# A change to a kernel

A Trainium2 kernel in raw Bass. Each change is traced through the code before it is run; then its result is given, and at the end why.

## The inputs

From the reference program:

~~~python
D_MODEL = 1024
BATCH = 1
SEQ = 1024
DEPTH = 1
D_MIX = D_MODEL
D_A = D_MIX // 2
D_B = D_MIX - D_A
HEAD_DIM = 64
N_GROUPS_A = D_A // HEAD_DIM
N_GROUPS_B = D_B // HEAD_DIM
K_SHORT = 3
K_CONFORMER = 31
K_FFN = 3
D_FF = 2816
D_IN = 3 * D_A + 2 * D_B
RMS_EPS = 1e-6
LN_EPS = 1e-5
DEPTH_2 = 2
N_A = DEPTH_2 // 2
N_B = DEPTH_2 - N_A
EXPAND = 2
A_WIDTH = EXPAND * D_MODEL
POOL_WINDOWS = (2, 4, 8, 16)
N_POOL_GROUPS = len(POOL_WINDOWS)
GROUP_WIDTH = A_WIDTH // N_POOL_GROUPS
N_HEADS = D_MODEL // HEAD_DIM
N_KV_HEADS = max(1, N_HEADS // 8)
GQA_GROUPS = N_HEADS // N_KV_HEADS
B_WIDTH = N_HEADS * HEAD_DIM
WINDOW = 128
BLOCK = 128
N_BUCKETS = 32
MAX_DISTANCE = 128
EPS = 1e-6
NEG_INF = -1e30
_drawn_inputs = setup_inputs
def setup_inputs(seed=0):
    out = dict(first_inputs(seed))
    for name, value in second_inputs(seed + 1).items():
        if name != "x":
            out[name + "_2"] = value
    return out
def setup_inputs(seed=0):
    import zlib
    import numpy as np
    out = dict(_drawn_inputs(seed))
    spreads = {}
    factors = {'conv_b_b': 4.085,
     'ln_b_b': 7.492,
     'norm_g_2': 4.152,
     'ada_b_2': 3.799,
     'a_scale_2': 3.038,
     'kv_norm_g_2': 8.0,
     'kv_ada_b_2': 8.0,
     'b_sinks_2': 64.0,
     'rel_bias_2': 3.25}
    for name, (base, spread) in spreads.items():
        noise = np.random.default_rng([zlib.crc32(name.encode()), seed]).standard_normal(out[name].shape)
        drawn = base * np.exp(spread * noise) if base else spread * noise
        out[name] = __import__('jax').numpy.asarray(drawn.astype(out[name].dtype))
    for name, factor in factors.items():
        out[name] = (out[name] * factor).astype(out[name].dtype)
    return out
~~~

## The kernel

This version passes the check below. Parts that the changes do not touch are left out, as marked.

~~~python
import math
from contextlib import ExitStack
import concourse.bass as bass
from concourse import mybir
P = 128
D = 1024
S = 1024
HALF = S // 2
KT = D // P
DM = 512
MT = DM // P
DFF = 2816
FT = DFF // P
TAPS = 31
POOL_WINDOWS = (2, 4, 8, 16)
GROUPS = len(POOL_WINDOWS)
HEADS, HD = 16, 64
BLOCK = 128
# ... lines 19 to 33 left out
PAIR_PLACES = ([n % 3 for n in range(14)]
               + [2] + [0, 1, 2] * 10 + [0, 1]
               + [0, 1, 2, 0, 1, 2, 1] * GROUPS)
SLAB_PLACE = [2 * p + h for p in PAIR_PLACES for h in (0, 1)]
# ... lines 38 to 40 left out
FFN_SLAB, POOL_SLAB, ATT_SLAB = 28, 94, 150
FFN_LOOPS = 10
ADA_FIRST = NADA - 6 * FFN_LOOPS
OUT_TILE = 16 + 24
FFN_TILE = OUT_TILE + 4 * 16
# ... lines 46 to 48 left out
Z_TILE = Q_TILE + 16
def slab_ends():
    ends, t = [], 0
    def products(slabs, crossed=True):
# ... lines 53 to 86 left out
def refill_after(g, per=0, times=1):
    need = []
    for i in range(times):
        at = g + (per[0] * i if per else 0)
        older = [o for o in range(at) if SLAB_PLACE[o] == SLAB_PLACE[at]]
        need.append((SLAB_END[older[-1]] if older else 0) - (per[1] * i if per else 0))
    return max(need)
# ... lines 94 to 98 left out
def build(nc, x_in, vec_in, slab_in, ada_in, c_in, rel_in, sink_in, row_scratch, skew_scratch, out):
# ... lines 100 to 102 left out
    with root:
        def sb(scope, name, shape, dt=f32):
            return scope.enter_context(nc.sbuf_tensor(name, shape, dt))
        def sem(name):
            return root.enter_context(nc.semaphore(name))
        X = sb(root, "stream", [P, KT, S])
        HH = sb(root, "norm_hi", [P, KT, S], f32r)
        HL = sb(root, "norm_lo", [P, KT, S], f32r)
        WH = [sb(root, f"w_hi{n}", [P, 1024], f32r) for n in range(6)]
        WL = [sb(root, f"w_lo{n}", [P, 1024], f32r) for n in range(6)]
        RAW = [sb(root, f"w_raw{n}", [P, 1024]) for n in range(2)]
        vec = sb(root, "vec", [P, NVEC])
        ones = sb(root, "ones", [P, P])
# ... lines 116 to 128 left out
        with ExitStack() as s:
            MYH = [sb(s, f"mix_y_hi{n}", [P, 2, S], f32r) for n in range(2)]
            MYL = [sb(s, f"mix_y_lo{n}", [P, 2, S], f32r) for n in range(2)]
            UB = [sb(s, f"glu{n}", [P, 1056]) for n in range(5)]
            rel = sb(s, "rel", [HEADS, BUCKETS])
            by_distance = sb(s, "by_distance", [HEADS, RLEN])
        with ExitStack() as s:
            FYH = sb(s, "ffn_y_hi", [P, 2, S], f32r)
            FYL = sb(s, "ffn_y_lo", [P, 2, S], f32r)
            ADA = sb(s, "ada_raw", [P, 6, 1024])
# ... lines 139 to 148 left out
        with ExitStack() as s:
            Q = sb(s, "q_then_o", [P, KT, S])
            KD = [sb(s, f"keys{n}", [P, S]) for n in range(2)]
# ... lines 152 to 155 left out
            AYH = sb(s, "att_y_hi", [P, 2, S], f32r)
            AYL = sb(s, "att_y_lo", [P, 2, S], f32r)
            AZ = sb(s, "att_gate", [P, 2, S])
        V = [w[:, :].rearrange("p (b c) -> p b c", b=NB) for w in (WH[2], WL[2])]
        PT = [w[:, :].rearrange("p (k h q) -> p k (h q)", k=2, h=4) for w in (WH[3], WL[3])]
# ... lines 161 to 166 stand in the diff
        setup_done = sem("setup_done")
        distance_done, rows_out, skew_out = (sem(n) for n in ("distance_done", "rows_out", "skew_out"))
        bias_ready = [sem(f"bias_ready{n}") for n in range(4)]
        raw_ready = [sem(f"raw_ready{n}") for n in range(2)]
        w_hi_done, slab_ready = sem("w_hi_done"), sem("slab_ready")
# ... lines 172 to 177 stand in the diff
        gained_square, gained_sum, sums_joined = (sem(n) for n in ("gained_square", "gained_sum", "sums_joined"))
        norm_done, hi_done, lo_done = sem("norm_done"), sem("hi_done"), sem("lo_done")
        stream_normed, pool_normed, stream_gained = sem("stream_normed"), sem("pool_normed"), sem("stream_gained")
        glu_done, conv_done, first_tap = sem("glu_done"), sem("conv_done"), sem("first_tap")
        prod_done, my_done, my_hi, my_lo = sem("prod_done"), sem("my_done"), sem("my_hi"), sem("my_lo")
        ln_sum, ln_centred, ln_square, ln_added, ln_var, ln_root, ln_rstd, ln_scaled, ln_silu = (
            sem(n) for n in ("ln_sum", "ln_centred", "ln_square", "ln_added", "ln_var", "ln_root", "ln_rstd",
                             "ln_scaled", "ln_silu"))
        f_conv, f_silu, f_mul, f_hi, f_lo = (sem(n) for n in ("f_conv", "f_silu", "f_mul", "f_hi", "f_lo"))
        c_loaded, c_ready, ada_loaded, ada_summed, ada_read = (
            sem(n) for n in ("c_loaded", "c_ready", "ada_loaded", "ada_summed", "ada_read"))
        gains_done = sem("gains_done")
        p_done, p_hi, p_lo, gy_hi, gy_lo = (sem(n) for n in ("p_done", "p_hi", "p_lo", "gy_hi", "gy_lo"))
        v_turned, v_hi, v_split, ident_zero, ident_done = (
            sem(n) for n in ("v_turned", "v_hi", "v_split", "ident_zero", "ident_done"))
        scored, biased, gap_done, exp_done, inv_done, normed, turned, turned_hi, turned_split, mixed, o_read = (
            sem(n) for n in ("scored", "biased", "gap_done", "exp_done", "inv_done", "normed", "turned",
                             "turned_hi", "turned_split", "mixed", "o_read"))
        az_done, ay_hi, ay_lo, out_done = sem("az_done"), sem("ay_hi"), sem("ay_lo"), sem("out_done")
        def hs(half):
            return slice(HALF * half, HALF * half + HALF)
        def body(t, half=None):
            return t[:, 16:16 + S] if half is None else t[:, 16 + HALF * half:16 + HALF * half + HALF]
        def slot(n):
            return body(T[(n % 4) // 2], n % 2)
# ... lines 203 to 213 stand in the diff
            return 1 if (u % 16) // 2 == 0 else 0
        def chunks(u, chunk=0):
            return sum(2 - first_chunk(w) for w in range(u)) + max(0, chunk - first_chunk(u))
        def sum_place(n, half):
            return SUM_PLAIN[:, hs(half)] if n == FIN1 else body(T[2], half)
        def piece(n, m):
            return body(T[1], m % 2) if n != ATT and m < 8 else slot(m)
        def gain(n, k):
            if n == MIX:
                return v("mix_g", k)
            if n == FFN:
# ... lines 225 to 229 left out
            at = KT * {POOL: 0, KV: 1, ATT: 2}[n] + k
            return gains[:, at:at + 1]
        def shift(n, k):
            if n not in (POOL, KV, ATT):
                return None
            at = {POOL: SHIFT0, KV: SHIFTKV, ATT: SHIFT1}[n] + k
# ... lines 236 to 238 left out
        def _(sp):
# ... lines 240 to 247 left out
            with sp.Fori(1, NSLAB // 2) as i:
                for n in range(2):
                    sp.wait_ge(slab_ready, 2 * i + n - 1)
                    sp.dma_start(RAW[n][:, :], slab_in[2 * i + n, :, :]).then_inc(raw_ready[n], 16)
            if NSLAB % 2:
                sp.wait_ge(slab_ready, NSLAB - 2)
                sp.dma_start(RAW[0][:, :], slab_in[NSLAB - 1, :, :]).then_inc(raw_ready[0], 16)
            for half in range(2):
                for k in range(0, KT, 2):
# ... lines 257 to 259 left out
                    sp.dma_start(out[:, k:k + 2, hs(half)], X[:, k:k + 2, hs(half)]).then_inc(out_done, 16)
            sp.wait_ge(out_done, 128)
        @block.gpsimd
        def _(gp):
            gp.wait_ge(setup_done, 1)
            def split(g, at, place, refill):
                if at >= 6:
                    gp.wait_ge(tiles, refill)
# ... lines 268 to 276 stand in the diff
            def sums(n, free=None, first=0, last=16):
                if free:
                    gp.wait_ge(*free)
                base = SUMS_BEFORE[n]
                for m in range(first, last):
                    half, k = divmod(m, 8)
                    dst = sum_place(n, half)
                    if k == 0:
                        continue
                    gp.wait_ge(square_done, 16 * base + m + 1)
                    if k > 1:
# ... lines 288 to 296 stand in the diff
                else:
                    gp.wait_ge(norm_done, 16)
                for half in range(2):
# ... lines 300 to 311 stand in the diff
                    gp.wait_ge(ln_square, MT * half + j + 1)
# ... lines 313 to 331 stand in the diff
            nc.gpsimd.affine_select(out=ident[:, :], in_=ident[:, :], compare_op=ALU.is_equal, fill=0.0, base=0,
                                    pattern=[[-1, P]], channel_multiplier=1).then_inc(ident_done, 1)
            straight(ATT_SLAB + 9, ATT_SLAB + 13)
            for u in range(32):
                lo = BLOCK if (u % 16) // 2 == 0 else 0
                gp.wait_ge(inv_done, u + 1)
                nc.gpsimd.tensor_tensor(PB[u % 4][:, :, lo:], PB[u % 4][:, :, lo:],
                                        total[:, u % 4, :].unsqueeze(2).to_broadcast([P, 4, 2 * BLOCK - lo]),
                                        ALU.mult).then_inc(normed, 1)
                if u in (8, 16):
                    g = ATT_SLAB + 12 + u // 8
# ... lines 343 to 346 left out
            for m in range(POOL_FROM, 16):
                gp.wait_ge(stream_gained, m - POOL_FROM + 1)
                gp.wait_ge(rstd_done, 2 * STATS_BEFORE[FIN2] + 2)
                part = X[:, m - 8, hs(1)]
                nc.gpsimd.tensor_tensor(part, part, body(T[2], 1), ALU.mult).then_inc(pool_normed, 1)
        @block.tensor
        def _(pe):
            def products(dst, terms):
                for n, (wh, wl, xh, xl) in enumerate(terms):
                    nc.tensor.matmul(dst, wh, xh, start=n == 0, stop=False)
                    nc.tensor.matmul(dst, wh, xl, start=False, stop=False)
# ... lines 358 to 363 stand in the diff
                    pe.wait_ge(sum_done, 14 * SUMS_BEFORE[n] + 7 * half + 7)
                nc.tensor.matmul(bank[(6 if n == FIN1 else 4) + half], ones[:, :], sum_place(n, half), start=True, stop=True
                                 ).then_inc(stat_done, 1)
            def slab_tile(t, place, half, at=None):
                terms = []
                for k in range(KT):
                    cols = slice(P * k, P * k + P)
                    terms.append((WH[place][:, cols], WL[place][:, cols], HH[:, k, hs(half)], HL[:, k, hs(half)]))
                products(bank[t % 4] if at is None else at, terms).then_inc(tiles, 1)
            def freed(j, own, own_base, before):
                if j >= 4:
                    pe.wait_ge(own, own_base + j - 3)
                else:
                    for reader, count in before:
                        pe.wait_ge(reader, count - 3 + j)
            def gated_pair(t, g, norm, before=()):
                pe.wait_ge(slab_ready, g + 2)
                place = SLAB_PLACE[g]
                for half in range(2):
# ... lines 383 to 389 stand in the diff
                        pe.wait_ge(lo_done, APPLIED_BEFORE[norm] + 8 * half + k + 1)
                        cols = slice(P * k, P * k + P)
                        xh, xl = HH[:, k, hs(half)], HL[:, k, hs(half)]
                        for n in range(2):
                            dst, wh, wl = bank[(t + 2 * half + n) % 4], WH[place + n][:, cols], WL[place + n][:, cols]
                            nc.tensor.matmul(dst, wh, xh, start=k == 0, stop=False)
                            nc.tensor.matmul(dst, wh, xl, start=False, stop=False)
                            last = nc.tensor.matmul(dst, wl, xh, start=False, stop=k == KT - 1)
                            if k == KT - 1:
                                last.then_inc(tiles, 1)
            def pair_job(t, g, place, own_base, before, crossed=True, part=range(4)):
# ... lines 401 to 427 left out
            for n in range(6):
                pair_job(16 + 4 * n, 8 + 2 * n, SLAB_PLACE[8 + 2 * n], 16 + 4 * n, [(act_read, 16 + 4 * n)],
                         crossed=False)
            def ln_sums(n, m):
                if (n, m) == (0, 4):
                    pe.wait_ge(conv_done, MT)
                    for half in range(2):
                        for j in range(MT):
                            last = nc.tensor.matmul(bank[4 + half], ones[:, :], body(UB[(j + 4) % 5], half),
# ... lines 437 to 447 left out
            for n in range(4):
                down_job(OUT_TILE + 16 * n, 20 + 2 * n, SLAB_PLACE[20 + 2 * n], 16 * n,
                         [(dve_read, 16 * n)] if n else [(act_read, 40)], MYH[n % 2], MYL[n % 2],
                         norm=FFN if n == 3 else None, between=lambda m, n=n: out_between(n, m))
            gated_pair(FFN_TILE, FFN_SLAB, FFN, [(dve_read, 64)])
            with pe.Fori(0, FFN_LOOPS) as i:
                t, g, a, d = FFN_TILE + 4 + 24 * i, FFN_SLAB + 2 + 6 * i, 44 + 8 * i, 64 + 16 * i
                at = FFN_SLAB + 2
# ... lines 456 to 466 left out
                for j in range(16):
# ... lines 468 to 470 left out
                    place = SLAB_PLACE[at + 4]
# ... lines 472 to 480 left out
            def pool_turn(i, first_turn=False, last_turn=False):
# ... lines 482 to 502 left out
                def group_product(j, first, before):
                    place = SLAB_PLACE[POOL_SLAB + 6 + first // 2]
# ... lines 505 to 516 left out
                def down(n, j, first):
                    pe.wait_ge(slab_ready, g + n + 2)
                    place = SLAB_PLACE[POOL_SLAB + n]
# ... lines 520 to 546 left out
            def query_pair(n, part=range(4)):
                g = ATT_SLAB + 3 + 2 * n
                pair_job(Q_TILE + 4 * n, g, SLAB_PLACE[g], 198 + 4 * n, [(act_read, 198 + 4 * n)],
                         crossed=False, part=part)
# ... lines 551 to 554 left out
            for b in range(NB):
                last = nc.tensor.transpose(bank[4 + b // 4][:, P * (b % 4):P * (b % 4) + P],
# ... lines 557 to 569 left out
            def scores(u):
# ... lines 571 to 575 left out
                for pos in range(4):
                    rows = slice(HD * (pos // 2), HD * (pos // 2) + HD)
                    dst = bank[4 + 2 * (u % 2) + pos // 2]
                    last = nc.tensor.matmul(dst[:, 256 * (pos % 2) + lo:256 * (pos % 2) + 256],
# ... lines 580 to 582 left out
            def turn(u):
                pe.wait_ge(normed, u + 1)
                for chunk in range(first_chunk(u), 2):
                    if u:
                        pe.wait_ge(turned_split, chunks(u - 1, chunk + 1))
                    for pos in range(4):
                        last = nc.tensor.transpose(bank[chunk][:, P * pos:P * pos + P],
# ... lines 590 to 627 left out
            for j in range(32):
# ... lines 629 to 632 left out
                if j == 19:
                    stat(FIN2, 0)
                freed(j, dve_read, d, before)
                place, cols = SLAB_PLACE[g + 2 * n], slice(P * e, P * e + P)
                yh, yl = ((AYH, AYL), (HH, HL))[n]
                products(bank[(t + j) % 4], [(WH[place + r][:, cols], WL[place + r][:, cols],
                                              yh[:, r, hs(half)], yl[:, r, hs(half)]) for r in range(2)]
                         ).then_inc(tiles, 1)
            stat(FIN2, 1)
# ... lines 642 to 649 stand in the diff
                elif half == 1:
                    act.wait_ge(sum_done, at + k - 1)
                nc.scalar.activation(squares(n, m), X[:, k, hs(half)], ACT.Square).then_inc(square_done, 1)
            def square_gained(m):
# ... lines 654 to 656 left out
                elif half == 1:
                    act.wait_ge(gained_sum, k + 6)
                nc.scalar.activation(SQ_GAINED[:, hs(m % 2)], X[:, k, hs(half)], ACT.Square, scale=gain(FIN1, k)
# ... lines 660 to 671 left out
            def hi(n, m):
                half, k = divmod(m, 8)
                act.wait_ge(norm_done, APPLIED_BEFORE[n] + m + 1)
                if shift(n, k) is None:
                    nc.scalar.copy(HH[:, k, hs(half)], piece(n, m)).then_inc(hi_done, 1)
                else:
                    nc.scalar.activation(HH[:, k, hs(half)], piece(n, m), ACT.Identity, bias=shift(n, k)
                                         ).then_inc(hi_done, 1)
            def norm_after_down(n, reads):
# ... lines 681 to 691 left out
                for m in range(6, 16):
                    hi(n, m)
            def read_tile(t, dst, func=ACT.Copy, scale=1.0):
                count, b = t if isinstance(t, tuple) else (t, t % 4)
                act.wait_ge(tiles, count + 1)
                nc.scalar.activation(dst, bank[b], func, scale=scale).then_inc(act_read, 1)
            act.dma_start(rel[:, :], rel_in).then_inc(rel_ready, 16)
            act.dma_start(sinks[:, :], sink_in).then_inc(sink_ready, 16)
            load_roots()
            for m in range(16):
# ... lines 702 to 715 stand in the diff
            for j in range(MT):
                for half in range(2):
                    if j:
# ... lines 719 to 724 stand in the diff
            for j in range(MT):
                t = 16 + 6 * j
# ... lines 727 to 734 left out
                act.wait_ge(prod_done, 2 * j + 2)
                nc.scalar.activation(body(T[0]), T[2][:, 15:15 + S], ACT.Identity, bias=zero[:, :],
# ... lines 737 to 742 stand in the diff
            for half in range(2):
                for j in range(MT):
                    act.wait_ge(ln_centred, MT * half + j + 1)
# ... lines 746 to 749 left out
                    nc.scalar.activation(slot(j), body(UB[(j + 4) % 5], half), ACT.Square).then_inc(ln_square, 1)
            for half in range(2):
                act.wait_ge(ln_var, half + 1)
                nc.scalar.activation(body(T[2], half), bank[4 + half], ACT.Sqrt, bias=eps[:, 1:2], scale=1.0 / DM
                                     ).then_inc(ln_root, 1)
# ... lines 755 to 802 stand in the diff
                square_gained(m)
                if m == 2:
                    load_roots()
                if m == 11:
                    mean_root(POOL, 0)
            for m in range(16):
# ... lines 809 to 824 stand in the diff
                    nc.scalar.copy(PH[:, n, :], body(src)).then_inc(p_hi, 1)
                for n in range(2):
# ... lines 827 to 832 stand in the diff
                        act.wait_ge(dve_read, base + m + 1)
                        nc.scalar.copy(GYH[:, e, hs(half)], body(T[1 + e], half)).then_inc(gy_hi, 1)
                y_his(0, d, t)
                for n in range(2):
# ... lines 837 to 844 stand in the diff
            act.wait_ge(tiles, ATT_TILE)
            act.wait_ge(skew_out, 16)
            def load_bias(n):
                act.dma_start(BIAS[:, 4 * (n % 2):4 * (n % 2) + 4, :],
                              bass.AP(skew_scratch.tensor, skew_scratch.offset + 4 * n * RLEN * P + BLOCK - 1,
# ... lines 850 to 855 stand in the diff
                    read_tile(t + 2 * half + n, KD[n][:, hs(half)])
            for half in range(2):
                read_tile(t + 4 + half, VT[:, hs(half)])
            for m in range(16):
# ... lines 860 to 865 stand in the diff
                                              [(0, 0), (0, 1), (1, 0), (1, 1)]):
                    if n < 3:
                        read_tile(t + 4 * n + j, Q[:, 2 * n + e, hs(half)], scale=HD ** -0.5)
            for n in range(2):
                act.wait_ge(v_turned, n + 1)
                nc.scalar.copy(WH[2][:, 512 * n:512 * n + 512], bank[4 + n]).then_inc(v_hi, 1)
            for u in range(32 + 4):
                if u < 4:
                    read_tile(Q_TILE + 12 + u, Q[:, 6 + u // 2, hs(u % 2)], scale=HD ** -0.5)
                if u >= 4:
# ... lines 876 to 880 left out
                    for side in range(2):
                        rows = slice(HD * side, HD * side + HD)
                        src = bank[2 + w % 2][HD * group:HD * group + HD, 2 * BLOCK * side:2 * BLOCK * side + 2 * BLOCK]
                        ins = nc.scalar.copy(Q[rows, tile:tile + 2, BLOCK * blk:BLOCK * blk + BLOCK],
# ... lines 885 to 934 left out
        def _(dve):
            steps = [0]
            def step(ins):
                steps[0] += 1
                ins.then_inc(dve_step, 1)
                dve.wait_ge(dve_step, steps[0])
# ... lines 941 to 944 left out
            def add_square(n, m):
                half, k = divmod(m, 8)
                if k == 0:
                    return
                dst = body(T[2], half)
                dve.wait_ge(square_done, 16 * SUMS_BEFORE[n] + m + 1)
                if k > 1:
                    dve.wait_ge(sum_done, 14 * SUMS_BEFORE[n] + 7 * half + k - 1)
                nc.vector.tensor_tensor(dst, squares(n, m - 1) if k == 1 else dst, squares(n, m), ALU.add
                                        ).then_inc(sum_done, 1)
# ... lines 955 to 964 left out
            def low(n, m):
# ... lines 966 to 968 left out
                if shift(n, k) is None:
                    ins = nc.vector.tensor_tensor(HL[:, k, hs(half)], src, HH[:, k, hs(half)].bitcast(f32), ALU.subtract)
                else:
                    ins = nc.vector.scalar_tensor_tensor(HL[:, k, hs(half)], src, shift(n, k),
# ... lines 973 to 985 left out
            def apply_early(n, j):
                if 2 <= j <= 8:
                    add_square(n, j - 1)
                if j == 10:
                    rstd(n, 0)
                if j >= 11:
                    scaled(n, j - 11)
                if j >= 12:
                    low(n, j - 12)
            def norm_stream(n, m):
                half, k = divmod(m, 8)
                if k == 0:
                    dve.wait_ge(rstd_done, 2 * STATS_BEFORE[n] + half + 1)
                part = X[:, k, hs(half)]
                r = sum_place(n, half)
                nc.vector.scalar_tensor_tensor(part, part, gain(n, k), r, ALU.mult, ALU.mult).then_inc(stream_normed, 1)
            def add_down(t, b0, d, gate=None, behind=None):
                dve.wait_ge(dve_read, d)
                for j in range(16):
                    half, e = divmod(j, 8)
                    dve.wait_ge(tiles, t + j + 1)
                    part = X[:, e, hs(half)]
                    src = bank[(b0 + j) % 4]
                    if gate is None:
                        ins = nc.vector.tensor_tensor(part, src, part, ALU.add)
                    else:
                        ins = nc.vector.scalar_tensor_tensor(part, src, mods[:, gate + e:gate + e + 1], part,
# ... lines 1013 to 1025 left out
            for buf in T:
                nc.vector.memset(buf[:, 0:16], 0.0)
                nc.vector.memset(buf[:, 16 + S:], 0.0)
            for buf in UB:
                nc.vector.memset(buf[:, 0:16], 0.0)
                nc.vector.memset(buf[:, 16 + S:], 0.0)
            step(nc.vector.memset(by_distance[:, :], NEG))
            dve.wait_ge(rel_ready, 16)
            first = 0
            for n in range(1, BLOCK + 1):
                if n == BLOCK or bucket_of(n) != bucket_of(first):
                    b = bucket_of(first)
                    last = nc.vector.tensor_copy(by_distance[:, 2 * BLOCK - n:2 * BLOCK - first],
# ... lines 1039 to 1066 stand in the diff
                    dve.wait_ge(act_read, 4 * j + 2 * half + 2)
                    nc.vector.tensor_tensor(body(UB[j], half), body(T[1], half), body(T[0], half), ALU.mult
                                            ).then_inc(glu_done, 1)
                conv_taps(UNIT_TAPS * j, UNIT_TAPS * j + UNIT_TAPS)
            rest = MT * TAPS - MT * UNIT_TAPS
            turns = [MT * UNIT_TAPS + rest * n // (3 * MT) for n in range(3 * MT + 1)]
            for j in range(MT):
# ... lines 1074 to 1076 left out
                step(nc.vector.scalar_tensor_tensor(body(T[0]), T[2][:, 16:16 + S], v("conv_a", 3 * j + 1), body(T[0]),
# ... lines 1078 to 1122 left out
            def behind_second(m):
# ... lines 1124 to 1134 left out
                elif m in (11, 12):
                    ln_low(m - 9)
                elif m > 12:
# ... lines 1138 to 1140 left out
            ln_scale(7)
            for m in range(4, 8):
                ln_low(m)
            add_out(2)
            dve.wait_ge(ln_scaled, 2 * MT)
            add_out(3, lambda m: apply_early(FFN, m))
            apply(FFN, 5)
            def ffn_conv(f, a, first_step, taps, free=True, last=False):
# ... lines 1149 to 1170 stand in the diff
            def ada_products(turn, at, count):
                dve.wait_ge(ada_loaded, 16 * turn + 16)
                dve.wait_ge(ada_read, turn + 1)
                for n in range(count):
                    ins = nc.vector.tensor_tensor_reduce(out=ADA[:, n, :], in0=ADA[:, n, :], in1=c_act[:, :], scale=1.0,
                                                         scalar=0.0, op0=ALU.mult, op1=ALU.add,
                                                         accum_out=ada_sum[:, n:n + 1])
                ins.then_inc(ada_summed, 1)
                dve.wait_ge(ada_summed, turn + 1)
                nc.vector.tensor_tensor(mods[:, bass.ds(at, count)], ada_sum[:, 0:count],
                                        vec[:, bass.ds(VEC["ada_b"] + at, count)], ALU.add).then_inc(ada_read, 1)
# ... lines 1182 to 1196 left out
            steps[0] = base + 4 * FFN_LOOPS
            dve.wait_ge(ada_read, FFN_LOOPS + 2)
            for at, scale, base_col in ((0, SCALE0, VEC["norm2_g"]), (KT, SCALEKV, VEC["kv_g"]),
                                        (2 * KT, SCALE1, VEC["norm2_g"] + KT)):
                nc.vector.scalar_tensor_tensor(gains[:, at:at + KT], mods[:, scale:scale + KT], 1.0,
                                               vec[:, base_col:base_col + KT], ALU.add, ALU.mult).then_inc(gains_done, 1)
            dve.wait_ge(gains_done, 3)
            nc.vector.tensor_tensor(gains[:, 0:KT], gains[:, 0:KT], vec[:, VEC["fin1_g"]:VEC["fin1_g"] + KT], ALU.mult
                                    ).then_inc(gains_done, 1)
            dve.wait_ge(gains_done, 4)
# ... lines 1207 to 1213 stand in the diff
                nc.vector.tensor_tensor(FYL[:, 1, hs(half)], y, FYH[:, 1, hs(half)].bitcast(f32), ALU.subtract
                                        ).then_inc(f_lo, 1)
            dve.wait_ge(f_lo, FT + 1)
# ... lines 1217 to 1225 left out
            def join_sums(half):
                dve.wait_ge(gained_sum, 7 * half + 7)
                dve.wait_ge(sum_done, 14 * SUMS_BEFORE[FIN1] + 7 * half + 7)
# ... lines 1229 to 1245 left out
            for g in range(GROUPS):
# ... lines 1247 to 1276 left out
                def group_y(first, t0, gates_read, d0):
                    for half in range(2):
                        for e in range(2):
                            m = 2 * half + e
                            dve.wait_ge(tiles, t0 + m + 1)
                            dve.wait_ge(act_read, gates_read)
                            nc.vector.scalar_tensor_tensor(body(T[1 + e], half), bank[m], v("a_scale", 4 * g + first + e),
                                                           SZ[:, e, hs(half)], ALU.mult, ALU.mult).then_inc(dve_read, 1)
                        for e in range(2):
                            m = 2 * half + e
                            dve.wait_ge(gy_hi, 8 * g + 2 * first + m + 1)
                            nc.vector.tensor_tensor(GYL[:, e, hs(half)], body(T[1 + e], half),
                                                    GYH[:, e, hs(half)].bitcast(f32), ALU.subtract).then_inc(gy_lo, 1)
# ... lines 1290 to 1293 left out
                group_y(2, t + 36, a + 16, d + 20)
                if g == GROUPS - 1:
                    dve.wait_ge(gy_lo, 8 * GROUPS)
                add_down(t + 40, 0, d + 24, GATE0,
                         behind=(lambda j: apply_early(KV, j)) if g == GROUPS - 1 else None)
            apply(KV, 5)
            apply(ATT)
            for n in range(2):
                dve.wait_ge(v_hi, n + 1)
                cols = slice(512 * n, 512 * n + 512)
                nc.vector.tensor_tensor(WL[2][:, cols], bank[4 + n], WH[2][:, cols].bitcast(f32), ALU.subtract
# ... lines 1305 to 1352 left out
            for n in range(1, 3):
                gated(n)
                first = Z_TILE + 8 + 20 * (n - 1)
# ... lines 1356 to 1359 left out
            first = Z_TILE + 48
# ... lines 1361 to 1380 left out
def kernel(x, norm_mix_g, w_in, conv_a_w, conv_b_w, conv_b_b, ln_b_g, ln_b_b, w_out, norm_ffn_g, w_gate, w_up,
# ... lines 1382 to 1389 left out
    def taps(w):
        w = np.asarray(w)
        return w.reshape(w.shape[0], -1, P).transpose(2, 1, 0).reshape(P, -1)
# ... lines 1393 to 1456 left out
~~~

## The check

Each version is built for the chip and then run in the instruction-level simulator with its race detector on. The run must end, and the outputs must be finite and agree with the reference within bounds. A version can fail by a data race, a semaphore race, a deadlock, NaN or inf, wrong values, a read of memory that it has not written, or a refusal by the build. The simulator fills memory that was never written with NaN and refuses most reads of bytes that still belong to an earlier tile.

## Change 1, to the kernel above

~~~diff
--- before.py
+++ after.py
@@ -161,6 +161,7 @@
         VT = PB[0][:, :, :].rearrange("p a b -> p (a b)")
         psum = root.enter_context(nc.psum_tensor("psum", [P, 8, 512], f32))
         bank = [psum[:, n, :] for n in range(8)]
+        ACC = psum[:, 6:8, :].rearrange("p a b -> p (a b)")
         vec_ready = sem("vec_ready")
         x_ready = [sem(f"x_ready{n}") for n in range(8)]
         rel_ready, sink_ready = sem("rel_ready"), sem("sink_ready")
@@ -172,6 +173,7 @@
         tiles = sem("tiles")
         act_read, dve_read = sem("act_read"), sem("dve_read")
         dve_step = sem("dve_step")
+        mix_square, mix_summed = sem("mix_square"), sem("mix_summed")
         square_done, sum_done, stat_done, root_done, rstd_done = (
             sem(n) for n in ("square_done", "sum_done", "stat_done", "root_done", "rstd_done"))
         table_loaded = sem("table_loaded")
@@ -203,11 +205,13 @@
         def v(name, n=0):
             return vec[:, VEC[name] + n:VEC[name] + n + 1]
         MIX, FFN, FIN1, POOL, KV, ATT, FIN2 = range(7)
-        SUMS_BEFORE = {MIX: 0, FFN: 1, FIN1: 2, KV: 3, FIN2: 4}
+        SUMS_BEFORE = {FFN: 0, FIN1: 1, KV: 2, FIN2: 3}
         STATS_BEFORE = {MIX: 0, FFN: 1, POOL: 2, FIN1: 3, KV: 4, FIN2: 5}
         APPLIED_BEFORE = {MIX: 0, FFN: 16, FIN1: 32, POOL: 32, KV: 48, ATT: 64, FIN2: 80}
         def squares(n, m):
             return body(T[0], m % 2)
+        def mix_squares(m):
+            return body(UB[(m % 8) // 2], m % 2)
         POOL_FROM = 13
         LN_ORDER = [(half, 2 * pair + e) for pair in range(MT // 2) for half in range(2) for e in range(2)]
         def first_chunk(u):
@@ -268,9 +272,14 @@
                 gp.wait_ge(raw_ready[at % 2], 8 * (g - at % 2) + 16)
                 nc.gpsimd.tensor_tensor(WH[place][:, :], RAW[at % 2][:, :], zero[:, :].to_broadcast([P, 1024]),
                                         ALU.add).then_inc(w_hi_done, 1)
+                lower(g, at, place)
+            def lower(g, at, place):
                 gp.wait_ge(w_hi_done, g + 1)
                 nc.gpsimd.tensor_tensor(WL[place][:, :], RAW[at % 2][:, :], WH[place][:, :].bitcast(f32),
                                         ALU.subtract).then_inc(slab_ready, 1)
+            def lows(first, last):
+                for g in range(first, last):
+                    lower(g, g, SLAB_PLACE[g])
             def straight(first, last):
                 for g in range(first, last):
                     split(g, g, SLAB_PLACE[g], refill_after(g))
@@ -288,9 +297,7 @@
                         gp.wait_ge(sum_done, 14 * base + 7 * half + k - 1)
                     nc.gpsimd.tensor_tensor(dst, squares(n, m - 1) if k == 1 else dst, squares(n, m), ALU.add
                                             ).then_inc(sum_done, 1)
-            straight(0, 2)
-            sums(MIX, first=8)
-            straight(2, 15)
+            lows(0, 14)
             for j in range(MT):
                 if j:
                     gp.wait_ge(my_done, 2 * j)
@@ -300,12 +307,11 @@
                     gp.wait_ge(act_read, 16 + 6 * j + 3 + half)
                     nc.gpsimd.tensor_tensor(body(T[2], half), body(T[0], half), body(T[1], half), ALU.mult
                                             ).then_inc(prod_done, 1)
-                split(15 + 3 * j, 15 + 3 * j, SLAB_PLACE[15 + 3 * j], refill_after(15 + 3 * j))
+                lows(14 + 3 * j, 17 + 3 * j)
                 for half in range(2):
                     gp.wait_ge(my_hi, 2 * j + half + 1)
                     nc.gpsimd.tensor_tensor(MYL[j // 2][:, j % 2, hs(half)], body(T[0], half),
                                             MYH[j // 2][:, j % 2, hs(half)].bitcast(f32), ALU.subtract).then_inc(my_lo, 1)
-                straight(16 + 3 * j, (18 if j < MT - 1 else 17) + 3 * j)
             for half in range(2):
                 dst = body(T[2], half)
                 for j in range(1, MT):
@@ -313,19 +319,18 @@
                     if j > 1:
                         gp.wait_ge(ln_added, 3 * half + j - 1)
                     nc.gpsimd.tensor_tensor(dst, slot(0) if j == 1 else dst, slot(j), ALU.add).then_inc(ln_added, 1)
-            straight(26, FFN_SLAB + 2)
-            sums(FFN, first=8)
+            lows(26, FFN_SLAB + 6)
             with gp.Fori(0, FFN_LOOPS) as i:
-                for n in range(FFN_SLAB + 2, FFN_SLAB + 8):
-                    split(n + 6 * i, n, SLAB_PLACE[n], refill_after(n, (6, 24), FFN_LOOPS) + 24 * i)
-            straight(POOL_SLAB - 4, POOL_SLAB + 1)
+                for n in range(FFN_SLAB + 6, FFN_SLAB + 12):
+                    lower(n + 6 * i, n, SLAB_PLACE[n])
+            lows(POOL_SLAB, POOL_SLAB + 2)
             sums(FIN1, (f_lo, FT + 1))
+            lows(POOL_SLAB + 2, POOL_SLAB + 6)
             with gp.Fori(0, GROUPS - 1) as i:
-                for n in range(POOL_SLAB + 1, POOL_SLAB + 15):
-                    split(n + 14 * i, n, SLAB_PLACE[n], refill_after(n, (14, 56), GROUPS - 1) + 56 * i)
-            straight(ATT_SLAB - 13, ATT_SLAB + 2)
-            sums(KV, first=8)
-            straight(ATT_SLAB + 2, ATT_SLAB + 9)
+                for n in range(POOL_SLAB + 6, POOL_SLAB + 20):
+                    lower(n + 14 * i, n, SLAB_PLACE[n])
+            lows(ATT_SLAB - 8, ATT_SLAB + 8)
+            straight(ATT_SLAB + 8, ATT_SLAB + 9)
             gp.wait_ge(lo_done, APPLIED_BEFORE[ATT] + 16)
             nc.gpsimd.memset(ident[:, :], 1.0).then_inc(ident_zero, 1)
             gp.wait_ge(ident_zero, 1)
@@ -358,6 +363,12 @@
                     last = nc.tensor.matmul(dst, wl, xh, start=False, stop=n == len(terms) - 1)
                 return last
             def stat(n, half):
+                if n == MIX:
+                    for k in range(KT):
+                        pe.wait_ge(mix_square, 8 * half + k + 1)
+                        nc.tensor.matmul(bank[4 + half], ones[:, :], mix_squares(8 * half + k), start=k == 0,
+                                         stop=k == KT - 1).then_inc(mix_summed if k < KT - 1 else stat_done, 1)
+                    return
                 if n == POOL:
                     pe.wait_ge(sums_joined, half + 1)
                 else:
@@ -383,7 +394,7 @@
                     for reader, count in before:
                         pe.wait_ge(reader, count - 2 + 2 * half)
                     for k in range(KT):
-                        if half == 0 and k == (6 if norm == MIX else 3) and norm != ATT:
+                        if half == 0 and k == 3 and norm != ATT:
                             stat(norm, 1)
                         if half == 0 and norm == POOL and k in (5, 6):
                             stat(FIN1, k - 5)
@@ -642,8 +653,23 @@
         @block.scalar
         def _(act):
             loads = [0]
+            def weight_hi(g, at, place, refill):
+                if refill is not None:
+                    act.wait_ge(tiles, refill)
+                act.wait_ge(raw_ready[at % 2], 8 * (g - at % 2) + 16)
+                nc.scalar.copy(WH[place][:, :], RAW[at % 2][:, :]).then_inc(w_hi_done, 1)
+            def weight_his(first, last):
+                for g in range(first, last):
+                    weight_hi(g, g, SLAB_PLACE[g], refill_after(g) if g >= 6 else None)
             def square(n, m):
                 half, k = divmod(m, 8)
+                if n == MIX:
+                    if half and k < KT - 1:
+                        act.wait_ge(mix_summed, k + 1)
+                    elif half:
+                        act.wait_ge(stat_done, 1)
+                    nc.scalar.activation(mix_squares(m), X[:, k, hs(half)], ACT.Square).then_inc(mix_square, 1)
+                    return
                 at = 14 * SUMS_BEFORE[n] + 7 * half
                 if k >= 2:
                     act.wait_ge(sum_done, at + k - 2 + (1 if k == 2 else 0))
@@ -702,14 +728,16 @@
                 if m % 2 == 0:
                     act.wait_ge(x_ready[m // 2], 16)
                 square(MIX, m)
-                if m == 8:
+                if m == 7:
+                    weight_his(0, 2)
+                if m == 9:
                     mean_root(MIX, 0)
-                if m >= 12:
-                    hi(MIX, m - 12)
-            for m in range(4, 16):
+            for m in range(16):
                 hi(MIX, m)
-                if m == 7:
+                if m == 4:
                     mean_root(MIX, 1)
+                if m in (7, 9, 11, 13):
+                    weight_his((m - 3) // 2, (m - 1) // 2)
             act.wait_ge(distance_done, 1)
             act.dma_start(row_scratch, by_distance[:, :]).then_inc(rows_out, 16)
             act.wait_ge(lo_done, 16)
@@ -719,6 +747,7 @@
                         act.wait_ge(glu_done, 2 * (j - 1) + half + 1)
                     read_tile(4 * j + 2 * half, body(T[1], half))
                     read_tile(4 * j + 2 * half + 1, body(T[0], half), ACT.Sigmoid)
+                weight_his(6 + 2 * j, 8 + 2 * j)
             act.wait_ge(rows_out, 16)
             act.dma_start(skew_scratch, row_scratch.unsqueeze(1).to_broadcast([HEADS, P, RLEN])).then_inc(skew_out, 16)
             act.wait_ge(glu_done, 2 * MT)
@@ -737,6 +766,7 @@
                                      scale=v("conv_a", 3 * j)).then_inc(first_tap, 1)
                 for half in range(2):
                     read_tile(t + 4 + half, body(T[1], half))
+                weight_his(14 + 3 * j, 17 + 3 * j)
                 for half in range(2):
                     act.wait_ge(my_done, 2 * j + half + 1)
                     nc.scalar.copy(MYH[j // 2][:, j % 2, hs(half)], body(T[0], half)).then_inc(my_hi, 1)
@@ -755,48 +785,57 @@
             for m, (half, j) in enumerate(LN_ORDER):
                 if m % 4 == 0:
                     act.wait_ge(tiles, OUT_TILE + 16 * (1 + j // 2))
+                    weight_his(26 + 2 * (m // 4), 28 + 2 * (m // 4))
                 c = body(UB[(j + 4) % 5], half)
                 act.wait_ge(ln_scaled, m + 1)
                 nc.scalar.activation(c, c, ACT.Silu, bias=v("ln_b", j), scale=v("ln_g", j)).then_inc(ln_silu, 1)
                 act.wait_ge(ln_silu, m + 1)
                 nc.scalar.copy(MYH[j // 2][:, j % 2, hs(half)], c).then_inc(my_hi, 1)
             norm_after_down(FFN, 48)
+            weight_his(30, 34)
             act.wait_ge(tiles, FFN_TILE)
             act.dma_start(ADA[:, 0:ADA_FIRST, :], ada_in[0:ADA_FIRST, :, :].rearrange("s p n -> p s n")
                           ).then_inc(ada_loaded, 16)
             act.dma_start(c_act[:, :], c_in).then_inc(c_loaded, 16)
-            def ffn_tile(f, t, b0, free_slot, place, y_free):
+            def ffn_tile(f, t, b0, free_slot, place, y_free, refill=None):
                 for n, (T_n, half) in enumerate(((0, 0), (1, 0), (0, 1), (1, 1))):
                     if free_slot:
                         act.wait_ge(f_conv if T_n == 0 else f_mul, f)
                     read_tile((t + n, (b0 + n) % 4), body(T[T_n], half))
+                if refill:
+                    refill()
                 act.wait_ge(f_conv, f + 1)
-                nc.scalar.activation(body(T[2]), body(T[2]), ACT.Silu).then_inc(f_silu, 1)
+                nc.scalar.activation(ACC, ACC, ACT.Silu).then_inc(f_silu, 1)
                 act.wait_ge(tiles, y_free)
                 act.wait_ge(f_mul, f + 1)
-                nc.scalar.copy(FYH[:, place, :], body(T[2])).then_inc(f_hi, 1)
+                nc.scalar.copy(FYH[:, place, :], ACC).then_inc(f_hi, 1)
             act.wait_ge(lo_done, APPLIED_BEFORE[FFN] + 16)
             ffn_tile(0, FFN_TILE, FFN_TILE, False, 0, FFN_TILE)
             act.wait_ge(c_loaded, 16)
             nc.scalar.activation(c_act[:, :], c_act[:, :], ACT.Silu).then_inc(c_ready, 1)
             with act.Fori(0, FFN_LOOPS) as i:
                 t = FFN_TILE + 4 + 24 * i
-                ffn_tile(2 * i + 1, t, FFN_TILE + 4, True, 1, t)
+                def refill(first, count, end):
+                    for n in range(FFN_SLAB + first, FFN_SLAB + first + count):
+                        weight_hi(n + 6 * i, n, SLAB_PLACE[n], end)
+                refill(6, 2, t)
+                ffn_tile(2 * i + 1, t, FFN_TILE + 4, True, 1, t, lambda: refill(8, 2, t + 4))
                 act.wait_ge(ada_summed, i + 1)
                 act.dma_start(ADA[:, :, :], ada_in[bass.ds(6 * i + ADA_FIRST, 6), :, :].rearrange("s p n -> p s n")
                               ).then_inc(ada_loaded, 16)
-                ffn_tile(2 * i + 2, t + 4, FFN_TILE + 8, True, 0, t + 24)
+                ffn_tile(2 * i + 2, t + 4, FFN_TILE + 8, True, 0, t + 24, lambda: refill(10, 2, t + 8))
             t = POOL_TILE - 20
             for half in range(2):
                 act.wait_ge(f_conv, FT - 1)
                 read_tile(t + half, body(T[0], half))
             act.wait_ge(f_conv, FT)
-            nc.scalar.activation(body(T[2]), body(T[2]), ACT.Silu).then_inc(f_silu, 1)
+            nc.scalar.activation(ACC, ACC, ACT.Silu).then_inc(f_silu, 1)
             for half in range(2):
                 act.wait_ge(f_mul, FT - 1)
                 read_tile(t + 2 + half, body(T[1], half))
                 act.wait_ge(f_mul, FT + half)
-                nc.scalar.copy(FYH[:, 1, hs(half)], body(T[2], half)).then_inc(f_hi, 1)
+                nc.scalar.copy(FYH[:, 1, hs(half)], bank[6 + half]).then_inc(f_hi, 1)
+            weight_his(POOL_SLAB, POOL_SLAB + 2)
             for m in range(16):
                 act.wait_ge(dve_read, 224 + m + 1)
                 square(FIN1, m)
@@ -809,16 +848,26 @@
                 hi(POOL, m)
                 if m == 5:
                     mean_root(POOL, 1)
+                if m in (7, 9):
+                    weight_his(POOL_SLAB + m - 5, POOL_SLAB + m - 3)
             for half in range(2):
                 mean_root(FIN1, half)
             act.wait_ge(lo_done, APPLIED_BEFORE[POOL] + 16)
-            def pool_turn(g, crossed=False):
+            def pool_turn(g, first_turn=False):
                 t, d = POOL_TILE + 56 * g, 240 + 40 * g
+                def refill(n, end):
+                    weight_hi(POOL_SLAB + n + 14 * g, POOL_SLAB + n, SLAB_PLACE[POOL_SLAB + n], t + end)
+                if not first_turn:
+                    for n in range(2, 6):
+                        refill(n, 0)
                 for n in range(4):
                     for half in range(2):
                         act.wait_ge(p_done, 4 * g + n + 1)
-                        at = n + 2 * half if crossed and n < 2 else 2 * n + half
+                        at = n + 2 * half if first_turn and n < 2 else 2 * n + half
                         read_tile((t + at, at % 4), body(T[0], half))
+                    if n % 2:
+                        refill(5 + n, 2 * n + 2)
+                        refill(6 + n, 2 * n + 2)
                     act.wait_ge(tiles, t - 16)
                     act.wait_ge(p_done, 4 * g + n + 2)
                     src = T[1]
@@ -827,6 +876,8 @@
                     act.wait_ge(dve_read, d - 16)
                     for half in range(2):
                         read_tile((t + 8 + 2 * n + half, (2 * n + half) % 4), SZ[:, n, hs(half)], ACT.Silu)
+                refill(10, 12)
+                refill(11, 12)
                 def y_his(first, base, free):
                     act.wait_ge(tiles, free)
                     for m, (e, half) in enumerate(((0, 0), (1, 0), (0, 1), (1, 1))):
@@ -837,8 +888,11 @@
                     act.wait_ge(dve_read, d + 4)
                     for half in range(2):
                         read_tile((t + 16 + 2 * n + half, (2 * n + half) % 4), SZ[:, n, hs(half)], ACT.Silu)
+                for n in range(12, 15):
+                    refill(n, 20)
                 y_his(2, d + 20, t + 36)
-            pool_turn(0, crossed=True)
+                refill(15, 40)
+            pool_turn(0, first_turn=True)
             with act.Fori(1, GROUPS) as g:
                 pool_turn(g)
             norm_after_down(KV, 384)
@@ -850,6 +904,7 @@
                                       [[RLEN - 1, P], [RLEN * P, 4], [1, 2 * BLOCK]])).then_inc(bias_ready[n], 16)
             load_bias(0)
             load_bias(1)
+            weight_his(ATT_SLAB + 2, ATT_SLAB + 5)
             t = ATT_TILE
             for half in range(2):
                 for n in range(2):
@@ -860,6 +915,7 @@
                 if m % 8 == 0:
                     act.wait_ge(tiles, ATT_TILE + 5 + m // 8)
                 hi(ATT, m)
+            weight_his(ATT_SLAB + 5, ATT_SLAB + 8)
             t = Q_TILE
             for n in range(4):
                 for j, (e, half) in enumerate([(0, 0), (1, 0), (0, 1), (1, 1)] if n == 0 else
@@ -1039,28 +1095,25 @@
                                                  rel[:, b:b + 1].to_broadcast([HEADS, n - first]))
                     first = n
             last.then_inc(distance_done, 1)
-            for k in range(1, KT):
-                add_square(MIX, k)
             rstd(MIX, 0)
             dve.wait_ge(vec_ready, 16)
             apply(MIX)
             def conv_taps(first, last):
                 for n in range(first, last):
                     j, tap = divmod(n, TAPS)
-                    u, c = UB[j], body(UB[(j + 4) % 5])
+                    u = UB[j]
                     w = v("conv_b", TAPS * j + tap)
                     window = u[:, 1 + tap:1 + tap + S]
                     if tap == 0:
                         dve.wait_ge(glu_done, 2 * j + 2)
                         if j:
                             dve.wait_ge(conv_done, j)
-                        step(nc.vector.tensor_scalar(c, window, w, v("conv_b_b", j), ALU.mult, ALU.add))
+                        step(nc.vector.tensor_scalar(ACC, window, w, v("conv_b_b", j), ALU.mult, ALU.add))
+                    elif tap < TAPS - 1:
+                        step(nc.vector.scalar_tensor_tensor(ACC, window, w, ACC, ALU.mult, ALU.add))
                     else:
-                        ins = nc.vector.scalar_tensor_tensor(c, window, w, c, ALU.mult, ALU.add)
-                        if tap == TAPS - 1:
-                            ins.then_inc(conv_done, 1)
-                        else:
-                            step(ins)
+                        nc.vector.scalar_tensor_tensor(body(UB[(j + 4) % 5]), window, w, ACC, ALU.mult, ALU.add
+                                                       ).then_inc(conv_done, 1)
             UNIT_TAPS = 15
             for j in range(MT):
                 for half in range(2):
@@ -1149,22 +1202,22 @@
                 if free:
                     dve.wait_ge(f_lo, f)
                 dve.wait_ge(act_read, a + (2 if last else 3))
-                ins = nc.vector.tensor_scalar(body(T[2]), T[0][:, 15:15 + S], taps(0), None, ALU.mult)
+                ins = nc.vector.tensor_scalar(ACC, T[0][:, 15:15 + S], taps(0), None, ALU.mult)
                 ins.then_inc(dve_step, 1)
                 dve.wait_ge(dve_step, first_step + 1)
-                ins = nc.vector.scalar_tensor_tensor(body(T[2]), T[0][:, 16:16 + S], taps(1), body(T[2]), ALU.mult, ALU.add)
+                ins = nc.vector.scalar_tensor_tensor(ACC, T[0][:, 16:16 + S], taps(1), ACC, ALU.mult, ALU.add)
                 ins.then_inc(dve_step, 1)
                 dve.wait_ge(dve_step, first_step + 2)
-                nc.vector.scalar_tensor_tensor(body(T[2]), T[0][:, 17:17 + S], taps(2), body(T[2]), ALU.mult, ALU.add
+                nc.vector.scalar_tensor_tensor(ACC, T[0][:, 17:17 + S], taps(2), ACC, ALU.mult, ALU.add
                                                ).then_inc(f_conv, 1)
                 dve.wait_ge(f_silu, f + 1)
                 if last:
                     return
                 dve.wait_ge(act_read, a + 4)
-                nc.vector.tensor_tensor(body(T[2]), body(T[2]), body(T[1]), ALU.mult).then_inc(f_mul, 1)
+                nc.vector.tensor_tensor(ACC, ACC, body(T[1]), ALU.mult).then_inc(f_mul, 1)
             def ffn_lo(f, place):
                 dve.wait_ge(f_hi, f + 1)
-                nc.vector.tensor_tensor(FYL[:, place, :], body(T[2]), FYH[:, place, :].bitcast(f32), ALU.subtract
+                nc.vector.tensor_tensor(FYL[:, place, :], ACC, FYH[:, place, :].bitcast(f32), ALU.subtract
                                         ).then_inc(f_lo, 1)
             def ffn_w(f):
                 return lambda n: v("conv_ffn", 3 * f + n)
@@ -1207,7 +1260,7 @@
             ffn_conv(FT - 1, 124, steps[0], ffn_w(FT - 1), last=True)
             steps[0] += 2
             for half in range(2):
-                y = body(T[2], half)
+                y = bank[6 + half]
                 dve.wait_ge(act_read, 126 + half + 1)
                 nc.vector.tensor_tensor(y, y, body(T[1], half), ALU.mult).then_inc(f_mul, 1)
                 dve.wait_ge(f_hi, FT + half)
~~~

### Trace

1. Hunks in order.
 - 161: `ACC`, PSUM banks 6 and 7 as [P, 1024].
 - 172: semaphores `mix_square`, `mix_summed`.
 - 203: `SUMS_BEFORE` loses MIX, the others drop by one; `mix_squares` is placed in `UB[0..3]`.
 - 268: `lower`/`lows` take the low half of a slab out of `split` on gpsimd.
 - 288, 300, 313: gpsimd runs `lows` in place of `straight`; `sums(MIX, first=8)`, `sums(FFN, first=8)` and `sums(KV, first=8)` go; `sums(FIN1, ...)` stays.
 - 358, 383: `stat(MIX, half)` sums squares by eight matmuls into `bank[4 + half]`; `stat(norm, 1)` is at k == 3 for all but ATT.
 - 642, 702 to 860: ScalarE gets `weight_hi`/`weight_his`, a MIX branch in `square`, and `ACC` in `ffn_tile`.
 - 1039: VectorE drops its MIX sums; the conv accumulates in `ACC`.
 - 1149, 1207: FFN conv, product and low part use `ACC`.

2. MIX squares. For m = 0..7 ScalarE writes `UB[0..3]` with `mix_square` 1..8. The PE waits `8 * half + k + 1`, and increments `mix_summed` for k = 0..6 and `stat_done` for k = 7. Square m = 8 waits `mix_summed` 1, m = 14 waits 7, m = 15 waits `stat_done` 1. Each overwrite thus follows its reader. The UB memsets touch only columns below 16 and from 1040 up, so the squares survive.

3. Can ScalarE block at `mean_root(MIX, 1)`, moved to after `hi(MIX, 4)`? It needs `stat(MIX, 1)`, which the PE reaches at k = 3 after `lo_done` 3 and `slab_ready` 2. `weight_his(0, 2)` comes at m == 7, before the squares that wait on the PE, so slabs 0 and 1 do not hang on it. `hi(4)` follows `norm_done` 5, and `piece` alternates two places of T[1], so low 2 has to come before piece 4 overwrites its place. The body of `apply` is left out, but POOL takes the same root only after `hi(5)`, so the earlier place asks less of VectorE.

4. First refills. After MIX, `weight_his(2..5)` needs no refill. In unit j, slabs 6+2j and 7+2j replace pair j, whose tiles end at 4j+4; `read_tile(4 * j + 3)` has already waited for that count. j = 0 gives slabs 6, 7 after tile 4; j = 3 gives 12, 13 after tile 16. In the next loop slabs 14..16 replace 8..10, all used by tile 22, and ScalarE has read tiles 20 and 21. For j = 3, slabs 23..25 replace 17..19, used by tile 40, and tile 39 has been read. gpsimd lowers in the same order after its products, whose `act_read` counts precede the weight copies. No cycle appears here.

5. `ACC` in the mixer. `scalar_tensor_tensor(ACC, window, w, ACC, ...)` has one tensor input in PSUM and an fp32 output, which the Trainium skill's PSUM page allows for VectorE. Every tap but the last is a `step`; the last writes `UB[(j + 4) % 5]` and increments `conv_done`, and tap 0 of j+1 waits `conv_done` j. The printed PE writes in that span use `bank[... % 4]` and `bank[4 + half]`, so banks 6 and 7 have no second user there.

6. `ACC` in the FFN. Conv increments `f_conv`; Silu in place, `f_silu`; product, `f_mul`; copy, `f_hi`; low part, `f_lo`. Each change of engine has a wait. FIN1 statistics write banks 6 and 7 only after gpsimd's `(f_lo, FT + 1)`. That suspicion is closed by that argument.

7. The removed sums. Who now adds the second half of the FFN squares? Before, VectorE's `apply_early(FFN, m)` ran `add_square` for `2 <= j <= 8`, squares 1 to 7: seven increments. gpsimd's `sums(FFN, first=8)` did m = 9..15, skipping k == 0: seven more, total 14, exactly what `stat(FFN, 1)` requires. The new gpsimd stream goes from the `ln_added` loop to `lows(26, FFN_SLAB + 6)` and straight into the `Fori`; no `sums` is between.

8. Could another engine have taken them over? The matmul form in `stat` is under `if n == MIX:`; FFN takes the old branch, `pe.wait_ge(sum_done, 14 * SUMS_BEFORE[n] + 7 * half + 7)`. With base 0 and half 1 that is 14. `square` has its accumulating change only for MIX. `apply` is left out but unchanged; had it summed the second half, the passing version would have added these squares twice and counted 21. So no FFN second-half adder remains.

9. Run the values. After MIX, `sum_done` is 0, as both MIX adders are gone and `SUMS_BEFORE[FFN]` is 0. The FFN first half takes it to 7, and `stat(FFN, 0)` passes at 7. In ScalarE, square m = 10 has half 1, k = 2, `at` = 7 and waits `at + k - 2 + 1` = 8. Nothing raises `sum_done` to 8, so ScalarE stops there, in `norm_after_down(FFN, 48)`.

10. Can the FIN1 sums supply the missing count? They wait `f_lo` FT + 1 = 23, which needs the FFN tiles. `gated_pair(FFN_TILE, FFN_SLAB, FFN, ...)` calls `stat(FFN, 1)` at k == 3 and waits for 14. The PE then produces no FFN tile, so `f_lo` stays 0. Every engine ends up waiting: gpsimd on `w_hi_done` for slab 30, since ScalarE never reaches `weight_his(30, 34)`; VectorE on the second-half root.

11. KV has the same gap: `sums(KV, first=8)` is removed and only `apply_early(KV, j)` adds. It is never reached. The later refills in the FFN and pool loops also come after the stop.

12. Weighing. The new accesses with most risk, the in-place PSUM accumulation and the squares in UB, are ordered by printed waits. The missing second-half FFN sum holds on every schedule: `sum_done` stays at 7 while ScalarE waits for 8 and the PE for 14. The forecast is a deadlock at the FFN norm.

Verdict before the run: it deadlocks (chance of passing: 4 in 100).

### Result

The version deadlocked.

~~~text
DeadlockException: Deadlock detected!
simulate(): machine quiescent with 22 timeline(s) still parked — deadlock:
  core 0 I-10023: parked on SemWait { wait: SyncWait { sync_type: semaphore, id: 139, ant_name: Some("hi_done"), wait_mode: sem_ge_imm, wait_value: Some(17), wait_reg: None }, receive_overhead_ns: 7 }
  core 0 I-12095: parked on SemWait { wait: SyncWait { sync_type: semaphore, id: 122, ant_name: Some("slab_ready"), wait_mode: sem_ge_reg, wait_value: None, wait_reg: Some("SP_tmp_70") }, receive_overhead_ns: 0 }
  core 0 I-2152: parked on SemWait { wait: SyncWait { sync_type: semaphore, id: 125, ant_name: Some("dve_read"), wait_mode: sem_ge_imm, wait_value: Some(62), wait_reg: None }, receive_overhead_ns: 12 }
[cut]
~~~

## Trying a fix

Trace steps 7 to 10 found this fault: `sum_done` stays at 7. VectorE is parked on `hi_done` 17 for the first FFN piece; `dve_read` 62 is the first-half count of `gated_pair(FFN_TILE, ...)`, so the PE stops before `stat(FFN, 1)`. Step 11 names the KV twin; both gpsimd sums must return.

~~~diff
--- before.py
+++ after.py
@@ -320,5 +320,7 @@
                         gp.wait_ge(ln_added, 3 * half + j - 1)
                     nc.gpsimd.tensor_tensor(dst, slot(0) if j == 1 else dst, slot(j), ALU.add).then_inc(ln_added, 1)
-            lows(26, FFN_SLAB + 6)
+            lows(26, FFN_SLAB + 2)
+            sums(FFN, first=8)
+            lows(FFN_SLAB + 2, FFN_SLAB + 6)
             with gp.Fori(0, FFN_LOOPS) as i:
                 for n in range(FFN_SLAB + 6, FFN_SLAB + 12):
@@ -330,5 +332,7 @@
                 for n in range(POOL_SLAB + 6, POOL_SLAB + 20):
                     lower(n + 14 * i, n, SLAB_PLACE[n])
-            lows(ATT_SLAB - 8, ATT_SLAB + 8)
+            lows(ATT_SLAB - 8, ATT_SLAB + 2)
+            sums(KV, first=8)
+            lows(ATT_SLAB + 2, ATT_SLAB + 8)
             straight(ATT_SLAB + 8, ATT_SLAB + 9)
             gp.wait_ge(lo_done, APPLIED_BEFORE[ATT] + 16)
~~~

Each restored call adds seven increments, giving `sum_done` 14 for FFN and 42 after KV, as the new bases ask. Placement matters: ScalarE copies slabs 28 and 29 before the FFN squares and slab 30 after them, slab 151 before the KV squares and slab 152 after them, and the split `lows` follow that order. The remaining risk is a fault in later refills or in `ACC` that the first stop hid; the printed counts show none. Chance of passing: 82 in 100.

The patched version passed the check.

The pass confirms that the two missing sums were the whole fault for this check; the patched version was not run on a chip. It cures the fault, although no run tested the KV call alone. It gives up taking these sums off gpsimd, whose later `lows` again stand behind them. VectorE's `add_square` is another place. The owners that the try gives for `hi_done` 17 and `dve_read` 62 are likely: the wait in `low` is left out.

## Why change 1 failed

A `wait_ge` needs its increments, and the rule is from the code: `stat` asks for fourteen adds per user of the sums, seven for each half. Before the change `sums(FFN, first=8)` and `sums(KV, first=8)` on gpsimd gave the second seven, and the bases in `SUMS_BEFORE` still count them. A chip would hang too (not run): the Trainium skill's hang page lists unsatisfiable semaphore waits as a cause.

The trace in hindsight. The forecast was right. Steps 7 to 9 decided it: seven adds remain and ScalarE needs 8.

Step 10 is false in two places. "The PE then produces no FFN tile" is true, but "calls `stat(FFN, 1)` at k == 3 and waits for 14" is not where it parks: a wait of 64 - 2 likely holds it at the head of `gated_pair`. "VectorE on the second-half root" is likely the `hi_done` wait for `low(FFN, 0)`. Step 12 repeats "the PE for 14". Step 5's "tap 0 of j+1 waits `conv_done` j" is off by one: `dve.wait_ge(conv_done, j)` stands in unit j, so unit j+1 waits for j+1; the order it argues for holds. Step 4's "After MIX" is loose: slabs 2 to 5 are copied between the MIX pieces, after `hi(MIX, 7)`, `hi(MIX, 9)`, `hi(MIX, 11)` and `hi(MIX, 13)`; that they need no refill wait is true.

Step 9 rests on the left-out body of `norm_after_down`, step 8 on that of `apply`. Step 11's KV gap is real in the failing version; the patched version closes it. The pass supports steps 2 to 6 for the simulator only.

To carry over. When code that increments a semaphore is removed from one engine, recount the increments that remain against each absolute wait on it, one user (here FFN, KV) at a time.
